# A change to a kernel

A Trainium2 kernel in Tile. Each change is traced through the code before it is run; then its result is given, and at the end why.

## The inputs

From the reference program:

~~~python
D_MODEL = 1024
BATCH = 1
SEQ = 256
DEPTH = 2
GRID_W = 64
CTX_LEN = 256
HEAD_DIM = 64
ROPE_BASE = 10000.0
EPS = 1e-6
NEG_INF = -1e30
Q_BLOCK = 128
MLA_HEADS = 8
MLA_NOPE = 64
MLA_ROPE = 32
MLA_V = 64
MLA_Q_RANK = 256
MLA_KV_RANK = 128
MLA_IN = MLA_Q_RANK + MLA_KV_RANK + MLA_ROPE
NA_HEADS = 8
NA_KR_MAX = 8
NA_KC = 16
NA_CB = 16
NA_KB = 2 * NA_KC
SWA_HEADS = 16
SWA_KV_HEADS = 2
SWA_WINDOW = 128
SWA_BLOCK = 128
D_FF = (-(-8 * D_MODEL // 3) + 255) // 256 * 256
EVEN_IN = MLA_IN + 3 * NA_HEADS * HEAD_DIM
EVEN_OUT = MLA_HEADS * MLA_V + NA_HEADS * HEAD_DIM
ODD_IN = (SWA_HEADS + 2 * SWA_KV_HEADS) * HEAD_DIM
ODD_OUT = SWA_HEADS * HEAD_DIM
N_EVEN = (DEPTH + 1) // 2
N_ODD = DEPTH // 2
GROUP_WIDTH = D_MODEL // 4
N_GROUPS = 5
MIX_WIDTH = N_GROUPS * GROUP_WIDTH
POOL_WINDOWS = (2, 4, 8, 16)
POOL_CH = GROUP_WIDTH // len(POOL_WINDOWS)
CONV_WIDTH = 31
SHORT_CONV_WIDTH = 3
DIFF_HEADS = 4
DIFF_HEAD_DIM = GROUP_WIDTH // (2 * DIFF_HEADS)
MEM_HEADS = 4
def setup_inputs(seed=0):
    out = dict(first_inputs(seed))
    for name, value in second_inputs(seed + 1).items():
        if name != "x":
            out[name + "_2"] = value
    return out
def setup_inputs(seed=0):
    import zlib
    import numpy as np
    out = dict(_drawn_inputs(seed))
    spreads = {}
    factors = {'mla_q_norm': 8.0,
     'mla_kv_norm': 8.0,
     'na_rel_bias': 8.0,
     'swa_sinks': 8.0,
     'conv_ln_g_2': 5.105,
     'conv_ln_b_2': 5.705,
     'diff_qk_norm_2': 6.627,
     'diff_subln_2': 6.081,
     'mem_norm_2': 4.293,
     'mem_qk_norm_2': 3.991,
     'group_norm_2': 2.784,
     'norm_ffn_2': 7.885}
    for name, (base, spread) in spreads.items():
        noise = np.random.default_rng([zlib.crc32(name.encode()), seed]).standard_normal(out[name].shape)
        drawn = base * np.exp(spread * noise) if base else spread * noise
        out[name] = jnp.asarray(drawn.astype(out[name].dtype))
    for name, factor in factors.items():
        out[name] = (out[name] * factor).astype(out[name].dtype)
    return out
~~~

## The kernel

This version passes the check below. Parts that the changes do not touch are left out, as marked.

~~~python
import math
from contextlib import ExitStack
import numpy as np
import concourse.bacc as _bacc
import concourse.bass as bass
import concourse.tile as tile
from concourse import mybir
from concourse.bass_utils import run_bass_kernel_spmd
FT = mybir.dt.float32
FR = mybir.dt.float32r
F16 = mybir.dt.float16
BF = mybir.dt.bfloat16
I32 = mybir.dt.int32
U32 = mybir.dt.uint32
AF = mybir.ActivationFunctionType
OP = mybir.AluOpType
AX = mybir.AxisListType
EPS = 1e-6
BIG = 1e30
DEPTH = 2
DFF = 2816
NFB = DFF // 128
WCH = 1024
POOL_WIN = (2, 4, 8, 16)
CONV_W = 31
CAND = [(a, b) for a in range(16) for b in range(16) if (a + 1) * (b + 1) <= 16]
# ... lines 27 to 37 stand in the diff
MIDK = 10
MQ, MN, MA = 1, 0, 3
NA = 64
GCH = (0, 64, 128)
# ... lines 42 to 44 left out
class Builder:
    def __init__(self, tc, i, out, stop=None):
        self.tc, self.nc, self.i, self.out, self.stop = tc, tc.nc, i, out, stop
        self.nlo = 0
        self.lo_pat = "gv"
    def pool(self, name, bufs=1, **kw):
        return self.tc.tile_pool(name=name, bufs=bufs, **kw)
    def stream(self, src, w=WCH):
        nc = self.nc
        raw = self.wp.tile([128, WCH], FT, name="raw", bufs=3)
        nc.sync.dma_start(raw[:, :w], src)
        hi = self.wp.tile([128, WCH], FR, name="hi", bufs=4)
# ... lines 57 to 62 left out
    def bank(self, tag, dt=FT):
        return self.pp.tile([128, 512], dt, name=tag, tag=tag, bufs=self.psb[tag])
    def mm3(self, out, wh, wl, xh, xl, start, stop):
        mm = self.nc.tensor.matmul
        mm(out, wh, xh, start=start, stop=False)
        mm(out, wh, xl, start=False, stop=False)
        mm(out, wl, xh, start=False, stop=stop)
    def lin(self, src, nblk, xh, xl, xs, T, evac, kc=8, tag="A", m=128, lead=1, first=False, last=0, mid=None, hooks=()):
# ... lines 71 to 102 left out
    def rstd(self, sets, T=256):
        return self.rs2(self.rs1(sets, T))
    def rs1(self, sets, T=256, pre=True):
        nc, V, sp = self.nc, self.nc.vector, self.sp
        nt = T // 128
# ... lines 108 to 112 left out
        for chunks, mat in sets:
            g = mat.shape[-1]
            offs.append((o, g))
            acc = None
            for j, a in enumerate(chunks):
# ... lines 118 to 121 left out
                if pre:
                    acc = sq
                if not pre or j == len(chunks) - 1:
                    for t in range(nt):
                        nc.tensor.matmul(cs[:, t * n + o:t * n + o + g], sq[:, t * 128:t * 128 + 128], mat,
# ... lines 127 to 129 left out
        N = nt * n
        v, y, t_ = self.tiny()
        yf = y.bitcast(FT)[:, :N]
        with self.tc.high_priority(offset=HPO):
            V.tensor_scalar(v[:, :N], cs[:, :N], EPS, None, op0=OP.add)
            self.newton(y[:, :N], v[:, :N], t_[:, :N])
        return yf, offs, n, nt
    def tiny(self):
        return (self.sp.tile([128, 32], FT, name="rs_v", bufs=2), self.sp.tile([128, 32], I32, name="rs_y", bufs=2),
                self.sp.tile([128, 32], FT, name="rs_t", bufs=2))
    def newton(self, y, v, t_):
        V = self.nc.vector
        yf = y.bitcast(FT)
        V.tensor_scalar(y, v.bitcast(I32), 1, None, op0=OP.logical_shift_right)
        V.tensor_scalar(y, y, -1, 0x5F3759DF, op0=OP.mult, op1=OP.add)
        V.tensor_scalar(v, v, -0.5, None, op0=OP.mult)
        for _ in range(3):
            V.tensor_tensor(out=t_, in0=yf, in1=yf, op=OP.mult)
            V.tensor_tensor(out=t_, in0=t_, in1=v, op=OP.mult)
            V.scalar_tensor_tensor(yf, t_, 1.5, yf, op0=OP.add, op1=OP.mult)
    def sums_final(self, X, g1):
        nc, V, sp = self.nc, self.nc.vector, self.sp
        cs = self.bank("C")
        acc = [None, None]
        for k in range(8):
            for j in range(2):
# ... lines 156 to 159 left out
                else:
                    acc[j] = sp.tile([128, 256], FT, name="fm", bufs=2)
                    V.tensor_copy(acc[j], sq)
        for j in range(2):
            for t in range(2):
                nc.tensor.matmul(cs[:, 2 * j + t:2 * j + t + 1], acc[j][:, t * 128:t * 128 + 128], self.c1024,
# ... lines 166 to 168 left out
        with self.tc.high_priority(offset=HPO):
            V.tensor_scalar(v[:, 0:4], cs[:, 0:4], EPS, None, op0=OP.add)
            self.newton(y[:, 0:2], v[:, 0:2], t_[:, 0:2])
            V.tensor_tensor(out=t_[:, 2:4], in0=yf[:, 0:2], in1=yf[:, 0:2], op=OP.mult)
            V.tensor_tensor(out=v[:, 2:4], in0=cs[:, 2:4], in1=t_[:, 2:4], op=OP.mult)
            V.tensor_scalar(v[:, 2:4], v[:, 2:4], EPS, None, op0=OP.add)
# ... lines 175 to 180 stand in the diff
        for k in range(8):
            nc.scalar.activation(uh[:, k], X[:, k], AF.Copy, scale=gain[:, k:k + 1])
            V.scalar_tensor_tensor(ul[:, k], X[:, k], gain[:, k:k + 1], uh[:, k].bitcast(FT),
                                   op0=OP.mult, op1=OP.subtract)
        box = []
        def h1():
            box.append(self.sums(X) if final is None else self.sums_final(X, final))
        def h2():
            box[:] = self.rs2(box[0])
            r = self.sp.tile([128, 256], FT, name="rr", bufs=1)
            nc.scalar.copy(r, box[0])
            box.append(r)
# ... lines 193 to 204 stand in the diff
    def rs2(self, st):
        nc, V, sp = self.nc, self.nc.vector, self.sp
        yf, offs, n, nt = st
        T = nt * 128
        res = []
        bank, used = None, 512
        for o, g in offs:
            if used + T > 512:
                bank, used = self.bank("B"), 0
            for t in range(nt):
                c = t * n + o
                if g == 1:
                    st = yf[:, c:c + 1].to_broadcast([128, 128])
                else:
                    R = sp.tile([128, 128], FT, name="rs_R", bufs=1)
                    V.tensor_copy(R.rearrange("p (g k) -> p g k", g=g),
                                  yf[:, c:c + g, None].to_broadcast([128, g, 128 // g]))
                    st = R
                nc.tensor.matmul(bank[:, used + t * 128:used + t * 128 + 128], st, self.ident, start=True, stop=True)
            res.append(bank[:, used:used + T])
            used += T
        return res
    def split(self, hi, lo, src, he="s", le="v"):
        nc = self.nc
        if he == "s":
            nc.scalar.copy(hi, src)
        else:
            nc.vector.tensor_copy(hi, src)
        e = nc.vector if le == "v" else nc.gpsimd
        e.tensor_tensor(out=lo, in0=src, in1=hi.bitcast(FT), op=OP.subtract)
    def sums(self, X):
        return self.rs1([([X[:, k] for k in range(8)], self.c1024)])
    def norm_mod(self, H, l, b0, xh, xl, vs=None, st=None):
        nc, M = self.nc, self.M
        for v in vs or range(len(H)):
            X = H[v]
            r, = self.rs2(self.sums(X) if st is None else st)
            st = None
            s = slice(v * 256, v * 256 + 256)
            for k in range(8):
                t = self.sp.tile([128, self.SW], FT, name="nt", bufs=3)[:, :256]
# ... lines 246 to 249 left out
    def norm_gain(self, X, gain, xh, xl, T=256, keep=None):
        nc = self.nc
        X = X if isinstance(X, list) else [X[:, k] for k in range(8)]
# ... lines 253 to 255 left out
                t = self.sp.tile([128, self.SW], FT, name="nt", bufs=3)[:, :T]
# ... lines 257 to 273 left out
            X = self.cp.tile([128, 8, 256], FT, name="X")
# ... lines 275 to 302 left out
        self.ident, self.ones256 = self.mats[:, 0:128], self.mats[:, 128:256]
        self.c1024, self.c256, self.c128 = (self.mats[:, j:j + 1] for j in (256, 257, 258))
        self.c64, self.c32 = self.mats[:, 259:261], self.mats[:, 261:265]
        self.M = cp.tile([128, 2, 48, 2], FT, name="M")
    def col(self, name, n=1):
        o = PPO[name]
        return self.PP[:, o:o + n]
# ... lines 310 to 314 left out
    def mods(self, l, n, hooks=()):
        nc = self.nc
        ps = self.bank("B")
        for c in range(4):
            raw = self.wp.tile([128, WCH], FT, name="raw", bufs=3)
# ... lines 320 to 337 left out
            raw = self.wp.tile([128, WCH], FT, name="raw", bufs=3)
# ... lines 339 to 353 left out
        for _ in range(n):
            if self.todo:
                self.mod_cols(*self.todo.pop(0))
    def attend(self, S, nk, scale, V, o, sink=None):
        nc, sp, ap = self.nc, self.sp, self.atp
        st = sp.tile([128, 10], FT, name="st", bufs=4)
# ... lines 360 to 377 left out
        pts = ap.tile([128, 4, 256], FT, name="pts", bufs=2)
# ... lines 379 to 390 left out
        hh = fp.tile([128, NFB, T], FR, name="hh")
        hl = fp.tile([128, NFB, T], FR, name="hl")
        gate = {}
        def evac(n, ps):
            if n % 2 == 0:
                s = self.sp.tile([128, self.SW], FT, name="nt", bufs=3)
                nc.scalar.activation(s[:, :T], ps[:, :T], AF.Silu)
                gate[0] = s
            else:
                f = n // 2
                h = self.sp.tile([128, self.SW], FT, name="nt", bufs=3)
                nc.vector.tensor_tensor(out=h[:, :T], in0=gate[0][:, :T], in1=ps[:, :T], op=OP.mult)
                self.split(hh[:, f], hl[:, f], h[:, :T], he="v")
        return hh, hl, evac
    def swiglu_down(self, l, H, T, hh, hl, mid=None):
# ... lines 406 to 432 left out
    def first(self, X):
        nc, i, tc = self.nc, self.i, self.tc
        with ExitStack() as ctx:
            hp = ctx.enter_context(self.pool("hres"))
            C = hp.tile([128, 8, 256], FT, name="HC")
            H = [X, C]
# ... lines 439 to 447 left out
                xh = fp.tile([128, 8, 512], FR, name="xh")
                xl = fp.tile([128, 8, 512], FR, name="xl")
# ... lines 450 to 464 left out
            self.mkT = kv.tile([128, 2, 256], FT, name="mkT")
            self.mv = kv.tile([128, 2, 256], FT, name="mv")
# ... lines 467 to 469 left out
            self.mh = mp.tile([128, 8, 256], FR, name="mh")
# ... lines 471 to 477 left out
                xh = fp.tile([128, 8, 256], FR, name="xh")
                xl = fp.tile([128, 8, 256], FR, name="xl")
# ... lines 480 to 484 left out
    def start(self, H, xr, xh, xl):
        nc, i, M = self.nc, self.i, self.M
        V = nc.vector
        src = (i["x0"], i["c0"])
# ... lines 489 to 512 left out
        self.lo_pat = "gv"
    def att0(self, H, hp):
        nc, i, tc = self.nc, self.i, self.tc
        with self.pool("att0") as ap:
            self.atp = ap
            xh = ap.tile([128, 8, 512], FR, name="xh")
            xl = ap.tile([128, 8, 512], FR, name="xl")
            nqk = ap.tile([128, 8, 512], FT, name="nqk")
            self.start(H, nqk, xh, xl)
            mq = ap.tile([96, 8, 512], FT, name="mq")
            mk = ap.tile([96, 8, 512], FT, name="mk")
            mv = ap.tile([128, 4, 512], FT, name="mv")
# ... lines 525 to 533 left out
                def ev_q(n, ps):
                    nc.scalar.copy(pq[:, n], ps)
# ... lines 536 to 556 left out
                        t = self.sp.tile([128, self.SW], FT, name="nt", bufs=3)[:, :256]
# ... lines 558 to 610 left out
            with self.pool("att0b") as bp:
                self.atp = bp
                oh = ap.tile([128, 8, 512], FR, name="xh")
                ol = ap.tile([128, 8, 512], FR, name="xl")
# ... lines 615 to 618 left out
                for blk in range(8):
                    for cs, part in ((0, "l"), (256, "c")):
                        po = self.bank("B")
                        for hh in range(2):
                            if blk < 4:
# ... lines 624 to 626 left out
                                V = mv
                            else:
# ... lines 629 to 632 left out
                                V = nv
# ... lines 634 to 636 left out
                                bias = bp.tile([128, 2, 256], FT, name="bias", bufs=2)
# ... lines 638 to 661 left out
                M = self.M
# ... lines 663 to 672 left out
    def att1(self, H, hp):
        nc, i, tc, M = self.nc, self.i, self.tc, self.M
        with self.pool("att1") as ap:
            self.atp = ap
            self.lo_pat = LP1
            xh = ap.tile([128, 8, 512], FR, name="xh")
            xl = ap.tile([128, 8, 512], FR, name="xl")
# ... lines 680 to 711 left out
            def ev_q(n, ps):
                qr = ap.tile([128, 256], FT, name="qr", bufs=2)
                nc.scalar.copy(qr, ps[:, :256])
                rot(q[:, n], qr)
            for a, b in QCUT:
                self.lin(i["w_oq"][a:b], b - a, xh, xl, slice(0, 256), 256, lambda n, ps: ev_q(n + a, ps),
                         lead=1 if a else 3)
                if a == 0:
                    st = self.sums(H[1])
# ... lines 721 to 725 left out
            for b in range(8):
                if b == MEMB:
                    self.memnorm(0, self.mt, self.mh, self.ml)
                po = self.bank("B")
                for g in range(2):
                    ps_ = slice(g * 64, g * 64 + 64)
                    S = []
# ... lines 733 to 754 left out
    def mem_k(self, l, kt, mh, ml, mid=None):
# ... lines 756 to 762 left out
    def mem_v(self, l, mh, ml):
        self.nform(self.i["w_mv"][l], mh, ml, lambda t, ps: self.nc.scalar.copy(self.mv[:, t], ps[:, :256]), "A")
    def nform(self, src, xh, xl, evac, tag):
        nc = self.nc
        mm = nc.tensor.matmul
        ps = [self.bank(tag) for _ in range(2)]
        for c in range(2):
            hi, lo = self.stream(src[c])
            for t in range(2):
                s = slice(t * 128, t * 128 + 128)
                for kk in range(4):
                    k = 4 * c + kk
                    ws = slice(kk * 256, kk * 256 + 256)
                    mm(ps[t][:, :256], xh[:, k, s], hi[:, ws], start=k == 0, stop=False)
                    mm(ps[t][:, :256], xl[:, k, s], hi[:, ws], start=False, stop=False)
                    mm(ps[t][:, :256], xh[:, k, s], lo[:, ws], start=False, stop=k == 7)
        for t in range(2):
            evac(t, ps[t])
    def head_norm(self, items):
        rr = self.rstd([([src], mat) for src, _, mat, _ in items])
        for r, (src, dst, _, gain) in zip(rr, items):
            self.nc.vector.scalar_tensor_tensor(dst, src, gain, r, op0=OP.mult, op1=OP.mult)
# ... lines 785 to 792 stand in the diff
            gain, final = self.col(o + "norm_mix", 8), None
            if l == 0:
                final, g2 = self.col("final_norm", 8), gain
                gain = p.tile([128, 8], FT, name="g12")
                nc.vector.tensor_tensor(out=gain, in0=final, in1=g2, op=OP.mult)
# ... lines 798 to 810 stand in the diff
                    t = self.sp.tile([128, self.SW], FT, name="nt", bufs=3)
                    nc.vector.scalar_tensor_tensor(t, cat[:, 2 * g + b], gn[:, 2 * g + b:2 * g + b + 1], r,
                                                   op0=OP.mult, op1=OP.mult)
                    self.split(ch[:, b], cl[:, b], t)
                W = [self.stream(i["w_out2"][l, 2 * g + b]) for b in range(2)]
                for m in range(4):
                    bank = self.bank("A")
                    for n in (2 * m, 2 * m + 1):
                        s = slice(n * 128, n * 128 + 128)
                        ps = bank[:, (n % 2) * 256:(n % 2) * 256 + 256]
                        for b, (hi, lo) in enumerate(W):
# ... lines 822 to 881 stand in the diff
                self.dump(X)
        self.lo_pat = old
    def lam(self, l, p):
# ... lines 885 to 887 left out
        pr = p.tile([128, 2, 32], FT, name="dlp")
        nc.vector.tensor_tensor(out=pr, in0=dl[:, 0::2], in1=dl[:, 1::2], op=OP.mult)
        s = p.tile([128, 4], FT, name="dls")
        nc.vector.tensor_reduce(out=s[:, 0:2], in_=pr, axis=AX.X, op=OP.add)
        nc.scalar.activation(s[:, 2:4], s[:, 0:2], AF.Exp)
        init = 0.8 - 0.6 * math.exp(-0.3 * l)
        nc.vector.scalar_tensor_tensor(s[:, 0:1], s[:, 2:3], init, s[:, 3:4], op0=OP.add, op1=OP.subtract)
        nc.vector.tensor_scalar(s[:, 1:2], s[:, 0:1], -1.0, None, op0=OP.mult)
        return s[:, 1:2]
    def conformer(self, l, p, hp, cat):
        nc, i = self.nc, self.i
# ... lines 899 to 937 stand in the diff
        dist = p.tile([128, 2, 256], FT, name="dist")
        nc.sync.dma_start(dist, i["dist"])
        scale = 32.0 ** -0.5
        slopes = [2.0 ** (-8.0 * (h + 1) / 4) for h in range(4)]
        sub = p.tile([128, 1], FT, name="sub")
# ... lines 943 to 999 stand in the diff
        pw = p.tile([128, 2, 128], FT, name="plw")
        nc.sync.dma_start(pw, i["pool_w"][l])
        rc = p.tile([128, 2, 256], FT, name="prc")
        nc.sync.dma_start(rc, i["pool_rc"])
        W = 272
        s2 = p.tile([128, 2, W], FT, name="s2")
        s4 = p.tile([128, 2, W], FT, name="s4")
        tt = nc.vector.tensor_tensor
        pl = p.tile([128, 2, 256], FT, name="pl")
        c = slice(8, 264)
        tt(out=s2[:, :, 1:W], in0=up[:, :, 0:W - 1], in1=up[:, :, 1:W], op=OP.add)
        tt(out=s4[:, :, 2:W - 1], in0=s2[:, :, 1:W - 2], in1=s2[:, :, 3:W], op=OP.add)
        tt(out=pl[0:64, 0], in0=s2[0:64, 0, c], in1=rc[0:64, 0], op=OP.mult)
        tt(out=pl[64:128, 0], in0=s4[64:128, 0, c], in1=rc[64:128, 0], op=OP.mult)
        s8 = p.tile([128, W], FT, name="s8")
        tt(out=s8[:, 4:W - 3], in0=s4[:, 1, 2:W - 5], in1=s4[:, 1, 6:W - 1], op=OP.add)
        tt(out=pl[0:64, 1], in0=s8[0:64, c], in1=rc[0:64, 1], op=OP.mult)
        s16 = p.tile([128, 256], FT, name="s16")
        tt(out=s16, in0=s8[:, 4:260], in1=s8[:, 12:268], op=OP.add)
        tt(out=pl[64:128, 1], in0=s16[64:128], in1=rc[64:128, 1], op=OP.mult)
        tt(out=pl, in0=pl, in1=up[:, :, c], op=OP.subtract)
        sc = self.col(o + "pool_scale", 2)
        for b in range(2):
            ps = self.bank("B")
            nc.tensor.matmul(ps[:, :256], pw[:, b], pl[:, b], start=True, stop=True)
            nc.vector.tensor_scalar(cat[:, b], ps[:, :256], sc[:, b:b + 1], None, op0=OP.mult)
    def peer(self, l, X):
        nc, i = self.nc, self.i
        o = f"2{l}"
        old = self.lo_pat
        self.lo_pat = "g"
        mm = nc.tensor.matmul
        with self.pool(f"peer{l}") as p:
            xh = p.tile([128, 8, 256], FR, name="xh")
            xl = p.tile([128, 8, 256], FR, name="xl")
# ... lines 1035 to 1040 left out
            def utile(n):
                hi, lo = self.stream(i["peer_u"][l, n])
                ps = self.bank("B")
# ... lines 1044 to 1047 left out
            with self.pool(f"route{l}") as rp:
                sc = [rp.tile([128, 16, 128], FT, name=f"sc{t}") for t in range(2)]
                subs = {}
                def score(n, q, sub):
                    s = self.bank("C")
                    for t in range(2):
                        mm(s[:, t * 128:t * 128 + 128], q[:, t * 128:t * 128 + 128], sub, start=True, stop=True)
# ... lines 1055 to 1066 stand in the diff
                u = [rp.tile([128, 8, 256], FR, name=n) for n in ("uh", "ul")]
                self.norm_lin(X, self.col(o + "norm_ffn", 8), i["peer_wq"][l, 0:NQ], NQ, u, xh, xl, ev_q)
                self.lin(i["peer_wq"][l, NQ:], 16 - NQ, xh, xl, slice(0, 256), 256, lambda n, ps: ev_q(n + NQ, ps))
                utile(0)
                while pend:
                    score(*pend.pop(0))
                res = [self.route(rp, sc[t]) for t in range(2)]
                for n in range(1, GCH[1]):
                    utile(n)
                    if n == RB:
                        for t in range(2):
                            self.route_end(rp, res[t], t, rt)
            with self.pool(f"vp{l}") as vp:
                acc = [[self.bank("A") for _ in range(2)] for _ in range(2)]
                act.append(vp.tile([128, NSLOT - NA, 256], FT, name="act1"))
# ... lines 1082 to 1140 left out
                if l + 1 < DEPTH:
                    mt = [vp.tile([128, 4, 256], FT, name=f"mt{j}", tag="o1", bufs=2) for j in range(2)]
                    mh = p.tile([128, 8, 256], FR, name="mh", tag="xh")
                    ml = p.tile([128, 8, 256], FR, name="ml", tag="xl")
                    self.memnorm(l + 1, mt, mh, ml)
                for t in range(2):
# ... lines 1147 to 1149 left out
                    for b in range(2):
                        pt = self.bank("C")
                        for k in range(4):
                            nc.tensor.transpose(pt[:, k * 128:k * 128 + 128],
                                                y[:, (4 * b + k) * 128:(4 * b + k) * 128 + 128], self.ident)
                        x = X[:, 4 * b:4 * b + 4, t * 128:t * 128 + 128]
                        nc.vector.tensor_tensor(out=x, in0=pt.rearrange("p (a b) -> p a b", a=4), in1=x, op=OP.add)
                if l + 1 < DEPTH:
                    kt = vp.tile([128, 2, 256], FT, name="kt", tag="oe")
                    self.mem_k(l + 1, kt, mh, ml)
                    self.mem_kn(l + 1, kt)
                    self.mem_v(l + 1, mh, ml)
        self.lo_pat = old
    def route(self, rp, sc):
        nc = self.nc
        V = nc.vector
        tv = rp.tile([128, 16, 16], FT, name="tv")
        ti = rp.tile([128, 16, 16], U32, name="ti")
        tf = rp.tile([128, 16, 16], FT, name="tf")
        def top16(val, idx, src, w):
            tmp = rp.tile([128, 128], FT, name="tmp", bufs=2)[:, :w]
            V.max(val[:, 0:8], src)
            V.max_index(idx[:, 0:8], val[:, 0:8], src)
            V.match_replace(tmp, val[:, 0:8], src, -3.0e38)
            V.max(val[:, 8:16], tmp)
            V.max_index(idx[:, 8:16], val[:, 8:16], tmp)
        for n in range(16):
            top16(tv[:, n], ti[:, n], sc[:, n], 128)
        V.tensor_copy(tf, ti)
        cand = rp.tile([128, 8, NCAND], FT, name="cand")
        cidx = rp.tile([128, 8, NCAND], FT, name="cidx")
# ... lines 1181 to 1215 left out
        be = rp.tile([128, 8, 16], FT, name="be", bufs=2)
        V.tensor_tensor(out=be, in0=bv, in1=bv[:, :, 0:1].to_broadcast([128, 8, 16]), op=OP.subtract)
        return res, be
    def route_end(self, rp, rb, t, rt):
        nc = self.nc
        V = nc.vector
        res, be = rb
        self.tc.keep_in_program_order(nc.scalar.activation(be, be, AF.Exp))
        sm = rp.tile([128, 8], FT, name="sm")
        V.tensor_reduce(out=sm, in_=be, axis=AX.X, op=OP.add)
        V.reciprocal(sm, sm)
        V.scalar_tensor_tensor(res[:, 2], be, GSC, sm[:, :, None].to_broadcast([128, 8, 16]), op0=OP.mult, op1=OP.mult)
        pt = self.bank("C")
# ... lines 1229 to 1231 left out
        with self.tc.high_priority(offset=HPO):
# ... lines 1233 to 1264 left out
    rows, cols = (t // 64).astype(np.float32), (t % 64).astype(np.float32)
    def rope(dim):
        half = dim // 2
# ... lines 1268 to 1275 left out
    r0 = np.zeros((128, 2, 256), np.float32)
# ... lines 1277 to 1279 left out
    r1 = np.stack([np.concatenate([c, c]), np.concatenate([s, s])], 1)
    qc, kc = np.arange(128) % 64, np.arange(256) % 64
    st = np.clip(qc - 8, 0, 48)
# ... lines 1283 to 1286 left out
    dist = np.abs((np.arange(2)[None, :, None] * 128 + p[:, None, None]) - t[None, None, :]).astype(np.float32)
# ... lines 1288 to 1293 left out
def _layout(a):
# ... lines 1295 to 1310 left out
        put(o + "diff_q", np.tile(a["diff_qk_norm_2"][l, 0], 4)[:, None])
        put(o + "diff_k", np.tile(a["diff_qk_norm_2"][l, 1], 4)[:, None])
# ... lines 1313 to 1315 left out
        put(o + "mem_q", np.tile(a["mem_qk_norm_2"][l, 0], 2)[:, None])
# ... lines 1317 to 1343 left out
    hq = np.arange(1024).reshape(16, 64)
    perm = np.concatenate([np.concatenate([hq[b], hq[b + 8]]) for b in range(8)])
# ... lines 1346 to 1351 left out
                          for l in range(DEPTH)])
    d["w_down"] = np.stack([_tblk(a["ffn_w_down"][l]) for l in range(DEPTH)])
    d["memT"] = _tok(a["mem_2"][0])
    d["w_mk"] = np.stack([_tblk(a["w_mem_kv_2"][l][:, :256]) for l in range(DEPTH)])
# ... lines 1356 to 1362 stand in the diff
    d["w_dv"] = np.stack([_nblk(w[l][:, 5 * G:6 * G], 4) for l in range(DEPTH)])
    d["lamb"] = np.broadcast_to(a["diff_lambda_2"][:, None], (DEPTH, 128, 4, 32))
    d["conv_pw"] = np.stack([_tblk(a["conv_pw_2"][l]).reshape(2, 128, 2, 128).transpose(1, 0, 2, 3)
                             for l in range(DEPTH)])
    pw = np.zeros((DEPTH, 128, 2, 128), f)
    for g in range(4):
        s = slice((g % 2) * 64, (g % 2) * 64 + 64)
        pw[:, s, g // 2, s] = a["pool_w_2"][:, g]
    d["pool_w"] = pw
# ... lines 1372 to 1387 left out
~~~

## The check

Each version is built for the chip and then run in the instruction-level simulator with its race detector on. The run must end, and the outputs must be finite and agree with the reference within bounds. A version can fail by a data race, a semaphore race, a deadlock, NaN or inf, wrong values, a read of memory that it has not written, or a refusal by the build. The simulator fills memory that was never written with NaN and refuses most reads of bytes that still belong to an earlier tile. Tile gives a tile its slot at its first write; tiles of one tag take their slots in the order in which the code first writes them, while other ready work may be reordered; a deadlock over slots is found when the kernel is built. The race detector takes semaphore waits and drains, with what follows from them, as order. Queue order serves between TensorE's matmuls and transposes, except in the row-tile case below; on another engine it does not order a compute instruction's write after an earlier compute instruction's read, whatever the distance. It also counts as data races, when nothing orders them, two engines on one PSUM bank and 32-partition quadrant, reads included; two matmuls from different row tiles of one tiling mode into one bank and quadrant; and two Pool instructions in which different Q7 cores both read or both write the same 16 partitions, the cores being counted from each operand's start partition. A wait on an engine's compute instruction covers its earlier compute instructions. Most reads of SBUF or PSUM bytes last written under another tensor's name are refused, padding included.

## Change 1, to the kernel above

~~~diff
--- before.py
+++ after.py
@@ -27,11 +27,14 @@
 NCAND = len(CAND)
 GSC = 2.0 ** 14
 NSLOT = 90
-GORD = (3, 4, 0, 1, 2)
+SEQ = ("qk hq dv hn cg mv d0 mq d1 mh mn up d2 sa d3 sb cv po r0 r3 dh dn r2 m0 g0 g3 m1 g2 cm cn r4 g4 r1 g1").split()
+NM = 8
 PTAPS = 0
 HPO = 2000
 NL = 2, 6
-NQ = 4
+LPM = "gv"
+NQ = 7
+XLP = "vv"
 MEMB = 2
 LP1 = "gv"
 QCUT = (0, 2), (2, 5), (5, 8)
@@ -175,6 +178,11 @@
             self.newton(y[:, 2:4], v[:, 2:4], t_[:, 2:4])
             V.tensor_tensor(out=yf[:, 2:4], in0=yf[:, 2:4], in1=yf[:, 0:2], op=OP.mult)
         return yf, [(2, 1), (0, 1)], 1, 2
+    def scaled(self, dst, ps, r):
+        if r is None:
+            self.nc.scalar.copy(dst, ps)
+        else:
+            self.nc.vector.tensor_tensor(out=dst, in0=ps, in1=r, op=OP.mult)
     def norm_lin(self, X, gain, src, n, u, xh, xl, evac, final=None):
         nc, V = self.nc, self.nc.vector
         uh, ul = u
@@ -193,12 +201,10 @@
             for k in range(8):
                 t = self.sp.tile([128, self.SW], FT, name="nt", bufs=3)[:, :256]
                 V.scalar_tensor_tensor(t, X[:, k], gain[:, k:k + 1], box[0], op0=OP.mult, op1=OP.mult)
-                self.split(xh[:, k], xl[:, k], t, le="g" if k % 2 else "v")
+                self.split(xh[:, k], xl[:, k], t, le=XLP[k % 2])
         def ev(j, ps):
-            t = self.sp.tile([128, self.SW], FT, name="nt", bufs=3)[:, :256]
-            V.tensor_tensor(out=t, in0=ps[:, :256], in1=box[-1], op=OP.mult)
-            evac(j, t)
-        self.lin(src, n, uh, ul, slice(0, 256), 256, ev, lead=n, hooks={NL[0]: h1, NL[1]: h2})
+            evac(j, ps[:, :256], box[-1])
+        self.lin(src, n, uh, ul, slice(0, 256), 256, ev, lead=4, hooks={NL[0]: h1, NL[1]: h2})
         if final is not None:
             for k in range(8):
                 V.scalar_tensor_tensor(X[:, k], X[:, k], final[:, k:k + 1], box[1], op0=OP.mult, op1=OP.mult)
@@ -785,8 +791,7 @@
     def mixer(self, l, X):
         nc, i = self.nc, self.i
         o = f"2{l}"
-        full = slice(0, 256)
-        old, self.lo_pat = self.lo_pat, "gv"
+        old, self.lo_pat = self.lo_pat, LPM
         with self.pool(f"mix{l}") as p, ExitStack() as late:
             xh = p.tile([128, 8, 256], FR, name="xh")
             xl = p.tile([128, 8, 256], FR, name="xl")
@@ -798,13 +803,71 @@
             cat = p.tile([128, 10, 256], FT, name="cat")
             lam = self.lam(l, p)
             gn = self.col(o + "group_norm", 10)
-            def lin(a, b, ev):
-                self.lin(i["w_in2"][l, a:b], b - a, xh, xl, full, 256, lambda n, ps: ev(n, ps[:, :256]),
-                         lead=1)
+            hp = p.tile([128, 2, 256 + CONV_W - 1], FT, name="hp")
+            nc.gpsimd.memset(hp, 0.0)
+            sg = p.tile([128, 2, 256], FT, name="sg")
+            half = CONV_W // 2
+            qk = p.tile([128, 4, 256], FT, name="qk")
+            qkn = p.tile([128, 4, 256], FT, name="qkn")
+            dv = p.tile([128, 2, 256], FT, name="dv")
+            mqt = p.tile([128, 2, 256], FT, name="mqt")
+            mqn = p.tile([128, 2, 256], FT, name="mqn")
+            up = p.tile([128, 2, 256 + 16], FT, name="up")
+            nc.gpsimd.memset(up, 0.0)
+            zp = p.tile([128, 2, 258], FT, name="zp")
+            nc.gpsimd.memset(zp, 0.0)
+            cg = p.tile([128, 2, 256], FT, name="cg")
+            st = {}
+            def ev_in(n, ps, r=None):
+                if n < 4:
+                    self.scaled(qk[:, n], ps, r)
+                elif n < 8:
+                    if r is not None:
+                        t = self.sp.tile([128, self.SW], FT, name="nt", bufs=3)[:, :256]
+                        self.scaled(t, ps, r)
+                        ps = t
+                    if n < 6:
+                        nc.scalar.activation(sg[:, n - 4], ps, AF.Sigmoid)
+                    else:
+                        nc.vector.tensor_tensor(out=hp[:, n - 6, half:half + 256], in0=sg[:, n - 6], in1=ps,
+                                                op=OP.mult)
+                elif n < 10:
+                    nc.scalar.copy(mqt[:, n - 8], ps)
+                elif n < 12:
+                    nc.scalar.copy(up[:, n - 10, 8:264], ps)
+                else:
+                    b = n % 2
+                    if n < 14:
+                        nc.scalar.copy(cg[:, b], ps)
+                    elif n < 16:
+                        nc.vector.tensor_tensor(out=zp[:, b, 1:257], in0=cg[:, b], in1=ps, op=OP.mult)
+                    else:
+                        y = p.tile([128, 256], FT, name="scy", bufs=2)
+                        w = self.col(o + "sconv", 6)
+                        nc.vector.tensor_scalar(y, zp[:, b, 0:256], w[:, 3 * b:3 * b + 1], None, op0=OP.mult)
+                        for t in (1, 2):
+                            nc.vector.scalar_tensor_tensor(y, zp[:, b, t:t + 256], w[:, 3 * b + t:3 * b + t + 1], y,
+                                                           op0=OP.mult, op1=OP.add)
+                        nc.vector.tensor_tensor(out=cat[:, 6 + b], in0=y, in1=ps, op=OP.mult)
+            def lin(a, b):
+                self.lin(i["w_in2"][l, a:b], b - a, xh, xl, slice(0, 256), 256,
+                         lambda n, ps: ev_in(a + n, ps[:, :256]))
+            with self.pool(f"mixu{l}") as pu:
+                u = [pu.tile([128, 8, 256], FR, name=n) for n in ("uh", "ul")]
+                self.norm_lin(X, gain, i["w_in2"][l, 0:NM], NM, u, xh, xl, ev_in, final)
+            q = self.atp = late.enter_context(self.pool(f"mixq{l}"))
+            D, dnorm = self.diff(l, q, qkn, dv, lam, cat)
+            cf = self.conformer(l, q, hp, cat)
+            def heads1(k, items):
+                st[k] = self.rs1([([src], mat) for src, _, mat, _ in items]), items
+            def heads2(k):
+                h, items = st.pop(k)
+                for r, (src, dst, _, gain) in zip(self.rs2(h), items):
+                    nc.vector.scalar_tensor_tensor(dst, src, gain, r, op0=OP.mult, op1=OP.mult)
+            def group1(g):
+                st[g] = self.rs1([([cat[:, 2 * g], cat[:, 2 * g + 1]], self.c256)])
             def group(g):
-                if self.stop == f"cat{l}":
-                    return
-                r, = self.rstd([([cat[:, 2 * g], cat[:, 2 * g + 1]], self.c256)])
+                r, = self.rs2(st.pop(g))
                 ch = q.tile([128, 2, 256], FR, name="ch", bufs=2)
                 cl = q.tile([128, 2, 256], FR, name="cl", bufs=2)
                 for b in range(2):
@@ -822,60 +885,36 @@
                             self.mm3(ps, hi[:, s], lo[:, s], ch[:, b], cl[:, b], b == 0, b == 1)
                     x = X[:, 2 * m:2 * m + 2].rearrange("p a b -> p (a b)")
                     nc.vector.tensor_tensor(out=x, in0=bank, in1=x, op=OP.add)
-            hp = p.tile([128, 2, 256 + CONV_W - 1], FT, name="hp")
-            nc.gpsimd.memset(hp, 0.0)
-            sg = p.tile([128, 2, 256], FT, name="sg")
-            half = CONV_W // 2
-            def ev_conv(n, ps):
-                if n < 2:
-                    nc.scalar.activation(sg[:, n], ps, AF.Sigmoid)
-                else:
-                    nc.vector.tensor_tensor(out=hp[:, n - 2, half:half + 256], in0=sg[:, n - 2], in1=ps, op=OP.mult)
-            with self.pool(f"mixu{l}") as up:
-                u = [up.tile([128, 8, 256], FR, name=n) for n in ("uh", "ul")]
-                self.norm_lin(X, gain, i["w_in2"][l, 0:4], 4, u, xh, xl, ev_conv, final)
+            def mem_v():
                 if l == 0:
                     self.mem_v(0, self.mh, self.ml)
                     self.memctx.close()
-            q = self.atp = late.enter_context(self.pool(f"mixq{l}"))
-            qk = p.tile([128, 4, 256], FT, name="qk")
-            qkn = p.tile([128, 4, 256], FT, name="qkn")
-            lin(4, 8, lambda n, ps: nc.scalar.copy(qk[:, n], ps))
-            self.head_norm([(qk[:, n], qkn[:, n], self.c32, self.col(o + ("diff_q" if n < 2 else "diff_k")))
-                            for n in range(4)])
-            dv = p.tile([128, 2, 256], FT, name="dv")
-            self.nform(i["w_dv"][l], xh, xl, lambda t, ps: nc.scalar.copy(dv[:, t], ps[:, :256]), "A")
-            mqt = p.tile([128, 2, 256], FT, name="mqt")
-            mqn = p.tile([128, 2, 256], FT, name="mqn")
-            lin(8, 10, lambda n, ps: nc.scalar.copy(mqt[:, n], ps))
-            self.head_norm([(mqt[:, n], mqn[:, n], self.c64, self.col(o + "mem_q")) for n in range(2)])
-            up = p.tile([128, 2, 256 + 16], FT, name="up")
-            nc.gpsimd.memset(up, 0.0)
-            lin(10, 12, lambda n, ps: nc.scalar.copy(up[:, n, 8:264], ps))
-            zp = p.tile([128, 2, 258], FT, name="zp")
-            nc.gpsimd.memset(zp, 0.0)
-            cg = p.tile([128, 2, 256], FT, name="cg")
-            def ev_sc(n, ps):
-                b = n % 2
-                if n < 2:
-                    nc.scalar.copy(cg[:, b], ps)
-                elif n < 4:
-                    nc.vector.tensor_tensor(out=zp[:, b, 1:257], in0=cg[:, b], in1=ps, op=OP.mult)
-                else:
-                    y = p.tile([128, 256], FT, name="scy", bufs=2)
-                    w = self.col(o + "sconv", 6)
-                    nc.vector.tensor_scalar(y, zp[:, b, 0:256], w[:, 3 * b:3 * b + 1], None, op0=OP.mult)
-                    for t in (1, 2):
-                        nc.vector.scalar_tensor_tensor(y, zp[:, b, t:t + 256], w[:, 3 * b + t:3 * b + t + 1], y,
-                                                       op0=OP.mult, op1=OP.add)
-                    nc.vector.tensor_tensor(out=cat[:, 6 + b], in0=y, in1=ps, op=OP.mult)
-            lin(12, 18, ev_sc)
-            self.diff(l, q, qkn, dv, lam, cat)
-            self.conformer(l, q, hp, cat)
-            self.memattn(l, q, mqn, cat)
-            self.pooling(l, q, up, cat)
-            for g in GORD:
-                group(g)
+            steps = {
+                "qk": lambda: None,
+                "hq": lambda: heads1("hq", [(qk[:, n], qkn[:, n], self.c32,
+                                             self.col(o + ("diff_q" if n < 2 else "diff_k"))) for n in range(4)]),
+                "hn": lambda: heads2("hq"),
+                "dv": lambda: self.nform(i["w_dv"][l], xh, xl, lambda t, ps: nc.scalar.copy(dv[:, t], ps[:, :256]),
+                                         "A"),
+                "cg": lambda: lin(NM, 8) if NM < 8 else None,
+                "mq": lambda: lin(8, 10), "up": lambda: lin(10, 12), "sa": lambda: lin(12, 15),
+                "sb": lambda: lin(15, 18),
+                "mh": lambda: heads1("mh", [(mqt[:, n], mqn[:, n], self.c64, self.col(o + "mem_q"))
+                                            for n in range(2)]),
+                "mn": lambda: heads2("mh"), "mv": mem_v,
+                "dh": lambda: heads1("dh", dnorm), "dn": lambda: heads2("dh"),
+                "cv": cf[0], "cm": cf[1], "cn": cf[2],
+                "po": lambda: self.pooling(l, q, up, cat),
+            }
+            for k in range(4):
+                steps[f"d{k}"] = lambda k=k: D(k)
+            for k in range(2):
+                steps[f"m{k}"] = lambda k=k: self.memattn(k, mqn, cat)
+            for g in range(5):
+                steps[f"r{g}"] = lambda g=g: group1(g)
+                steps[f"g{g}"] = lambda g=g: group(g)
+            for k in SEQ:
+                steps[k]()
             if self.stop == f"cat{l}":
                 nc.sync.dma_start(self.out, cat)
             if self.stop == f"xm{l}":
@@ -899,39 +938,45 @@
         o = f"2{l}"
         w = self.col(o + "conv", 2 * CONV_W)
         acc = p.tile([128, 2, 256], FT, name="cacc")
-        for b in range(2):
-            c = b * CONV_W
-            part = None
-            for t in range(CONV_W - PTAPS, CONV_W):
-                pr = p.tile([128, 256], FT, name="cpr", bufs=3)
-                nc.scalar.activation(pr, hp[:, b, t:t + 256], AF.Copy, scale=w[:, c + t:c + t + 1])
+        st = []
+        def taps():
+            for b in range(2):
+                c = b * CONV_W
+                part = None
+                for t in range(CONV_W - PTAPS, CONV_W):
+                    pr = p.tile([128, 256], FT, name="cpr", bufs=3)
+                    nc.scalar.activation(pr, hp[:, b, t:t + 256], AF.Copy, scale=w[:, c + t:c + t + 1])
+                    if part is not None:
+                        nc.gpsimd.tensor_tensor(out=pr, in0=pr, in1=part, op=OP.add)
+                    part = pr
+                nc.vector.tensor_scalar(acc[:, b], hp[:, b, 0:256], w[:, c:c + 1], None, op0=OP.mult)
+                for t in range(1, CONV_W - PTAPS):
+                    nc.vector.scalar_tensor_tensor(acc[:, b], hp[:, b, t:t + 256], w[:, c + t:c + t + 1], acc[:, b],
+                                                   op0=OP.mult, op1=OP.add)
                 if part is not None:
-                    nc.gpsimd.tensor_tensor(out=pr, in0=pr, in1=part, op=OP.add)
-                part = pr
-            nc.vector.tensor_scalar(acc[:, b], hp[:, b, 0:256], w[:, c:c + 1], None, op0=OP.mult)
-            for t in range(1, CONV_W - PTAPS):
-                nc.vector.scalar_tensor_tensor(acc[:, b], hp[:, b, t:t + 256], w[:, c + t:c + t + 1], acc[:, b],
-                                               op0=OP.mult, op1=OP.add)
-            if part is not None:
-                nc.vector.tensor_tensor(out=acc[:, b], in0=acc[:, b], in1=part, op=OP.add)
-        pw = p.tile([128, 2, 2, 128], FT, name="pw")
-        nc.sync.dma_start(pw, i["conv_pw"][l])
-        ps = self.bank("C")
-        for b in range(2):
-            nc.tensor.matmul(ps[:, :256], self.ones256, acc[:, b], start=b == 0, stop=b == 1)
-        for b in range(2):
-            nc.vector.tensor_tensor(out=acc[:, b], in0=acc[:, b], in1=ps[:, :256], op=OP.subtract)
-        r, = self.rstd([([acc[:, 0], acc[:, 1]], self.c256)])
-        y = p.tile([128, 2, 256], FT, name="cy")
-        g, b_ = self.col(o + "ln_g", 2), self.col(o + "ln_b", 2)
-        for b in range(2):
-            nc.vector.tensor_tensor(out=acc[:, b], in0=acc[:, b], in1=r, op=OP.mult)
-            nc.scalar.activation(y[:, b], acc[:, b], AF.Silu, bias=b_[:, b:b + 1], scale=g[:, b:b + 1])
-        for n in range(2):
-            ps = self.bank("B")
-            for k in range(2):
-                nc.tensor.matmul(ps[:, :256], pw[:, n, k], y[:, k], start=k == 0, stop=k == 1)
-            nc.scalar.copy(cat[:, 2 + n], ps[:, :256])
+                    nc.vector.tensor_tensor(out=acc[:, b], in0=acc[:, b], in1=part, op=OP.add)
+        def mean():
+            ps = self.bank("C")
+            for b in range(2):
+                nc.tensor.matmul(ps[:, :256], self.ones256, acc[:, b], start=b == 0, stop=b == 1)
+            for b in range(2):
+                nc.vector.tensor_tensor(out=acc[:, b], in0=acc[:, b], in1=ps[:, :256], op=OP.subtract)
+            st.append(self.rs1([([acc[:, 0], acc[:, 1]], self.c256)]))
+        def tail():
+            r, = self.rs2(st[0])
+            pw = p.tile([128, 2, 2, 128], FT, name="pw")
+            nc.sync.dma_start(pw, i["conv_pw"][l])
+            y = p.tile([128, 2, 256], FT, name="cy")
+            g, b_ = self.col(o + "ln_g", 2), self.col(o + "ln_b", 2)
+            for b in range(2):
+                nc.vector.tensor_tensor(out=acc[:, b], in0=acc[:, b], in1=r, op=OP.mult)
+                nc.scalar.activation(y[:, b], acc[:, b], AF.Silu, bias=b_[:, b:b + 1], scale=g[:, b:b + 1])
+            for n in range(2):
+                ps = self.bank("B")
+                for k in range(2):
+                    nc.tensor.matmul(ps[:, :256], pw[:, n, k], y[:, k], start=k == 0, stop=k == 1)
+                nc.scalar.copy(cat[:, 2 + n], ps[:, :256])
+        return taps, mean, tail
     def diff(self, l, p, qkn, dv, lam, cat):
         nc, i = self.nc, self.i
         o = f"2{l}"
@@ -943,57 +988,58 @@
         init = 0.8 - 0.6 * math.exp(-0.3 * l)
         nc.vector.tensor_scalar(sub, self.col(o + "subln"), 1.0 - init, None, op0=OP.mult)
         ot = p.tile([128, 2, 256], FT, name="dot")
-        for b in range(2):
-            po = self.bank("B")
-            for hh in range(2):
-                h = 2 * b + hh
-                hs = slice(32 * h, 32 * h + 32)
-                a = p.tile([128, 2, 256], FT, name="da", bufs=2)
+        po = {}
+        def head(h):
+            b, hh = divmod(h, 2)
+            hs = slice(32 * h, 32 * h + 32)
+            if hh == 0:
+                po[b] = self.bank("B")
+            a = p.tile([128, 2, 256], FT, name="da", bufs=2)
+            for q in range(2):
+                S = self.bank("A")
+                for j in range(2):
+                    nc.tensor.matmul(S[:, j * 256:j * 256 + 256], qkn[hs, j, q * 128:q * 128 + 128],
+                                     qkn[hs, 2 + j], start=True, stop=True)
+                e = p.tile([128, 2, 256], FT, name="de", bufs=2)
+                st = self.sp.tile([128, 10], FT, name="st", bufs=4)
+                nc.vector.scalar_tensor_tensor(e, dist[:, q, None, :].to_broadcast([128, 2, 256]),
+                                               -slopes[h] / scale, S.rearrange("p (a b) -> p a b", a=2),
+                                               op0=OP.mult, op1=OP.add)
+                nc.vector.reduce_max(st[:, 0:2], e, axis=AX.X)
+                nc.vector.tensor_scalar(st[:, 2:4], st[:, 0:2], -scale, None, op0=OP.mult)
+                for j in range(2):
+                    nc.scalar.activation(e[:, j], e[:, j], AF.Exp, bias=st[:, 2 + j:3 + j], scale=scale,
+                                         accum_out=st[:, 4 + j:5 + j])
+                nc.vector.reciprocal(st[:, 6:8], st[:, 4:6])
+                nc.vector.tensor_scalar(e[:, 1], e[:, 1], st[:, 7:8], lam, op0=OP.mult, op1=OP.mult)
+                nc.vector.scalar_tensor_tensor(a[:, q], e[:, 0], st[:, 6:7], e[:, 1], op0=OP.mult, op1=OP.add)
+            pt = self.bank("C")
+            for k in range(2):
                 for q in range(2):
-                    S = self.bank("A")
-                    for j in range(2):
-                        nc.tensor.matmul(S[:, j * 256:j * 256 + 256], qkn[hs, j, q * 128:q * 128 + 128],
-                                         qkn[hs, 2 + j], start=True, stop=True)
-                    e = p.tile([128, 2, 256], FT, name="de", bufs=2)
-                    st = self.sp.tile([128, 10], FT, name="st", bufs=4)
-                    nc.vector.scalar_tensor_tensor(e, dist[:, q, None, :].to_broadcast([128, 2, 256]),
-                                                   -slopes[h] / scale, S.rearrange("p (a b) -> p a b", a=2),
-                                                   op0=OP.mult, op1=OP.add)
-                    nc.vector.reduce_max(st[:, 0:2], e, axis=AX.X)
-                    nc.vector.tensor_scalar(st[:, 2:4], st[:, 0:2], -scale, None, op0=OP.mult)
-                    for j in range(2):
-                        nc.scalar.activation(e[:, j], e[:, j], AF.Exp, bias=st[:, 2 + j:3 + j], scale=scale,
-                                             accum_out=st[:, 4 + j:5 + j])
-                    nc.vector.reciprocal(st[:, 6:8], st[:, 4:6])
-                    nc.vector.tensor_scalar(e[:, 1], e[:, 1], st[:, 7:8], lam, op0=OP.mult, op1=OP.mult)
-                    nc.vector.scalar_tensor_tensor(a[:, q], e[:, 0], st[:, 6:7], e[:, 1], op0=OP.mult, op1=OP.add)
-                pt = self.bank("C")
-                for k in range(2):
-                    for q in range(2):
-                        nc.tensor.transpose(pt[:, k * 256 + q * 128:k * 256 + q * 128 + 128],
-                                            a[:, q, k * 128:k * 128 + 128], self.ident)
-                pts = p.tile([128, 2, 256], FT, name="dpt", bufs=2)
-                nc.scalar.copy(pts.rearrange("p a b -> p (a b)"), pt)
-                for k in range(2):
-                    nc.tensor.matmul(po[hh * 64:hh * 64 + 64, :256], dv[:, k, h * 64:h * 64 + 64], pts[:, k],
-                                     start=k == 0, stop=k == 1)
-            nc.scalar.copy(ot[:, b], po[:, :256])
-        self.head_norm([(ot[:, b], cat[:, 4 + b], self.c64, sub) for b in range(2)])
-    def memattn(self, l, p, mqn, cat):
+                    nc.tensor.transpose(pt[:, k * 256 + q * 128:k * 256 + q * 128 + 128],
+                                        a[:, q, k * 128:k * 128 + 128], self.ident)
+            pts = p.tile([128, 2, 256], FT, name="dpt", bufs=2)
+            nc.scalar.copy(pts.rearrange("p a b -> p (a b)"), pt)
+            for k in range(2):
+                nc.tensor.matmul(po[b][hh * 64:hh * 64 + 64, :256], dv[:, k, h * 64:h * 64 + 64], pts[:, k],
+                                 start=k == 0, stop=k == 1)
+            if hh:
+                nc.scalar.copy(ot[:, b], po[b][:, :256])
+        return head, [(ot[:, b], cat[:, 4 + b], self.c64, sub) for b in range(2)]
+    def memattn(self, b, mqn, cat):
         nc = self.nc
-        for b in range(2):
-            po = self.bank("B")
-            for hh in range(2):
-                hs = slice(hh * 64, hh * 64 + 64)
-                h = 2 * b + hh
-                S = []
-                sb = self.bank("A")
-                for q in range(2):
-                    nc.tensor.matmul(sb[:, q * 256:q * 256 + 256], mqn[hs, b, q * 128:q * 128 + 128],
-                                     self.mkT[hs, b], start=True, stop=True)
-                    S.append(sb[:, q * 256:q * 256 + 256])
-                self.attend(S, 2, 0.125, lambda k, h=h: self.mv[:, k, h * 64:h * 64 + 64], po[hs, :256])
-            nc.scalar.copy(cat[:, 8 + b], po[:, :256])
+        po = self.bank("B")
+        for hh in range(2):
+            hs = slice(hh * 64, hh * 64 + 64)
+            h = 2 * b + hh
+            S = []
+            sb = self.bank("A")
+            for q in range(2):
+                nc.tensor.matmul(sb[:, q * 256:q * 256 + 256], mqn[hs, b, q * 128:q * 128 + 128],
+                                 self.mkT[hs, b], start=True, stop=True)
+                S.append(sb[:, q * 256:q * 256 + 256])
+            self.attend(S, 2, 0.125, lambda k, h=h: self.mv[:, k, h * 64:h * 64 + 64], po[hs, :256])
+        nc.scalar.copy(cat[:, 8 + b], po[:, :256])
     def pooling(self, l, p, up, cat):
         nc, i = self.nc, self.i
         o = f"2{l}"
@@ -1055,12 +1101,12 @@
                     for t in range(2):
                         nc.vector.tensor_copy(sc[t][:, n], s[:, t * 128:t * 128 + 128])
                 pend = []
-                def ev_q(n, ps):
+                def ev_q(n, ps, r=None):
                     if n % 4 == 0:
                         subs[0] = rp.tile([128, 4, 128], FT, name="sub", bufs=2)
                         nc.sync.dma_start(subs[0], i["subk"][l, :, n:n + 4])
                     q = rp.tile([128, 256], FT, name="q", bufs=2)
-                    nc.scalar.copy(q, ps[:, :256])
+                    self.scaled(q, ps[:, :256], r)
                     pend.append((n, q, subs[0][:, n % 4]))
                     if n > 0:
                         score(*pend.pop(0))
@@ -1356,7 +1402,7 @@
     d["w_mv"] = np.stack([_nblk(a["w_mem_kv_2"][l][:, 256:], 4) for l in range(DEPTH)])
     w = a["w_in_2"]
     G = 256
-    cols = np.concatenate([np.arange(2 * G, 3 * G), np.arange(G, 2 * G), np.arange(3 * G, 5 * G),
+    cols = np.concatenate([np.arange(3 * G, 5 * G), np.arange(2 * G, 3 * G), np.arange(G, 2 * G),
                            np.arange(9 * G, 10 * G), np.arange(0, G), np.arange(8 * G, 9 * G),
                            np.arange(6 * G, 7 * G), np.arange(7 * G, 8 * G)])
     d["w_in2"] = np.stack([_tblk(w[l][:, cols]) for l in range(DEPTH)])
~~~

### Trace

1. The hunks, in order.
 - Constants: `GORD` goes. `SEQ`, `NM = 8`, `LPM`, `NQ = 7` and `XLP` arrive.
 - `scaled`: ScalarE copy, or VectorE product, out of PSUM.
 - `norm_lin`: `xl` split on VectorE; `ev` passes raw PSUM plus `box[-1]`; `lead=4`.
 - `mixer`: tiles of `p` are created early; one `ev_in`; `rs1` and `rs2` are called apart; steps run in the order of `SEQ`; `mixq` opens before `memctx.close()`.
 - `conformer`: split into `taps`, `mean`, `tail`.
 - `diff`: `head(h)` plus a norm list, with `po[b]` of tag B kept over two calls.
 - `memattn`: one block per call.
 - `peer`: `ev_q` takes `r`. `_layout`: `cols` reordered.

2. Do the columns match `ev_in`? With G=256, a block of 128 columns gives two per G. Blocks 0-3 are 3G..5G (q,k), 4-5 are 2G..3G (gate), 6-7 are G..2G (value), 8-9 are 9G (memory q), 10-11 are 0..G (pool), 12-13 are 8G, 14-15 are 6G, 16-17 are 7G.
 In the old order the gate had 0-1, the value 2-3, qk 4-7 and the rest the same. `ev_in` sends n<4 to `qk`, 4-5 to Sigmoid into `sg[:, 0..1]`, 6-7 to `hp`, 12-13 to `cg`, 14-15 to `zp`, 16-17 to the taps. All agree.

3. `norm_lin` with n=8 and `lead=4`: is `box[-1]` the SBUF copy `rr` when `ev` first runs? Hooks sit at 2 and 6. The passing call had n=4 and still needed hook 6, so the key is not a block number below n. The body of `lin` is left out, so the exact moment cannot be shown. `box[1]` stays in a B bank until the `final` loop; between, `ev_in` allocates no bank at all and `ev_q` only C through `score`. No third B bank is asked for there.

4. `scaled` operands: `in0=ps` lies in PSUM, `in1=r` is `rr` in SBUF. The Trainium skill's PSUM page allows VectorE one tensor input from PSUM, so this is legal. For n=4..7 the product lands in an `nt` tile before Sigmoid or the multiply into `hp`. `hp` was cleared by `nc.gpsimd.memset(hp, 0.0)` and Tile orders that overlap.

5. `peer`, NQ=7: n=0 loads `sub` 0-3, n=4 loads 4-7, n=6 is the last in the first call; n=7 comes through `n + NQ` and uses `subs[0][:, 3]` of the same tile; n=8 and n=12 load again. `q` has two slots: at n, q(n) is written while q(n-1) is pending, then `score(*pend.pop(0))` frees it. At n=15 the `while pend` loop takes the last. Two live at most, so it closes.

6. `diff` split: `po[0]` is taken in d0 and finished in d1, with only `mq` between (tag A through `lin`). `po[1]` spans d2, `sa`, d3, again only tag A between. Within a head the sequence is the former one. `memattn(k, mqn, cat)` uses `self.atp`, set to `q` earlier. `late` closures `k=k`, `g=g` bind values properly. `taps` leaves `acc` for `mean`, and `st[0]` is read by `tail` after `mean` appended it.

7. Space: `mixq` now opens while the memory pool with `mh` (8 KiB) and `ml` is still held for l=0. Many pools are left out, so no total can be formed. This remains a risk only.

8. Now the split norms. `rs1` returns `yf = y.bitcast(FT)[:, :N]`, a view of `y`, from `tiny`: `self.sp.tile([128, 32], I32, name="rs_y", bufs=2)`. Formerly, in the mixer steps, `rstd` ran `rs2` right after `rs1`. Now `rs2` comes later, and it is the last reader: `st = yf[:, c:c + 1].to_broadcast([128, 128])` goes straight into the matmul. A `rs_y` slot is thus held from the r-step to the g-step. Are two slots enough?
 Count over `SEQ`:
 - hq: takes one; hn reads it. One live, then none.
 - mh, mn: the same.
 - r0: `group1(0)` takes Y1 (live: Y1).
 - r3: takes Y2 (live: Y1, Y2).
 - dh: `heads1("dh", dnorm)` takes Y3. Both slots are held: Y1 until g0, Y2 until g3.
 - dn: reads Y3.
 - r2: takes Y4.
 - m0, g0 (reads Y1), g3 (reads Y2).

9. Could the scheduler avoid the shortage by running g0's `rs2` ahead of dh? That matmul's inputs, Y1 and `ident`, are ready after r0. Its output is `self.bank("B")`. Tiles of one tag are first written in code order. B tiles after r3 are: dn's bank from `rs2`, m0's `po`, then g0's bank.
 Dn's bank is first written by a matmul whose stationary operand is `rs_R`, filled by `V.tensor_copy(R..., yf[:, c:c + g, None]...)` because `c64` has g=2, and that `yf` is Y3. So g0's bank may be written only after dn's bank, dn's bank only after Y3, and Y3 only after Y1 is released by g0's matmul. That is a cycle. Y2 is no way out: g3's B bank comes after g0's.

10. Does anything printed free Y1 sooner? `st[g]` keeps the tuple with the view, and no copy of it is made; `rs_v` and `rs_t` are dead after `newton`, but `rs_y` is not. `tiny` is untouched by the diff. The hidden lines of `rs1` precede `v, y, t_ = self.tiny()`, so they do not alter which tile is returned. `high_priority` changes rank, not slot count. The cycle holds on every schedule.

11. Remaining places: cm holds its own `rs_y` until cn with nothing taken between. Then r4, g4 and r1, g1 pair up. Those add nothing.

12. Weighing: the column order, evacuation and PSUM uses close. Space and the hidden `lin` stay unproven. The `rs_y` cycle Y1 to g0 to B order to dn to Y3 to Y1 is certain from printed lines, and it is met when the slots are assigned. The forecast is a deadlock over slots, reported at build.

Verdict before the run: it deadlocks (chance of passing: 5 in 100).

### Result

The version deadlocked.

~~~text
DeadlockException: Deadlock detected!
Tile rs_y_10564 (needed by I-10567, InstTensorScalarPtr from kernel.py::146) is waiting for a slot of tag 'rs_y' (without tag= or offset=, a tile's tag is its name) of pool 'small2' (bufs=2); all of that tag's slots are held by rs_y_10515, rs_y_10539.
Tile hi_10887 (needed by I-10888, InstTensorCopy from kernel.py::60) is waiting for a slot of tag 'hi' (without tag= or offset=, a tile's tag is its name) of pool 'weights' (bufs=4); all of that tag's slots are held by hi_10679, hi_10685, hi_10760, hi_10766.
Tile raw_11043 (needed by I-11044, InstDMACopy from kernel.py::58) is waiting for a slot of tag 'raw' (without tag= or offset=, a tile's tag is its name) of pool 'weights' (bufs=3); all of that tag's slots are held by raw_10885, raw_10891, raw_11037.
If the tiles on a line above must be live at the same time, raise bufs= for their tag or give some of them another tag.
  line 1429, in kernel: with tile.TileContext(nc) as tc:
~~~

## Trying a fix

Steps 8 and 9 found it: Y1 and Y2 are likely rs_y_10515 and rs_y_10539, and dh's Y3 is the waiting rs_y_10564, against bufs=2. The hi and raw waits likely follow from it. `SEQ` needs three live slots, at dh and again at r2, so `tiny` must supply three.

~~~diff
--- before.py
+++ after.py
@@ -139,5 +139,5 @@
         return yf, offs, n, nt
     def tiny(self):
-        return (self.sp.tile([128, 32], FT, name="rs_v", bufs=2), self.sp.tile([128, 32], I32, name="rs_y", bufs=2),
+        return (self.sp.tile([128, 32], FT, name="rs_v", bufs=2), self.sp.tile([128, 32], I32, name="rs_y", bufs=3),
                 self.sp.tile([128, 32], FT, name="rs_t", bufs=2))
     def newton(self, y, v, t_):
~~~

With three slots, dh gets the free one, dn releases it, and r2 takes it while Y1 and Y2 wait for g0 and g3. The live count never passes three, and dn's B bank no longer depends on g0. `rs_v` and `rs_t` end inside `newton`. The cost is 128 bytes per partition in `small2`, whose total is not printed. A hidden fault in the reordered steps or in left-out `lin` lines is the remaining risk. Chance of passing: 86 in 100.

The patched version was refused by the build.

~~~text
ValueError: Not enough space for pool "route0" with 55.28125 kb per partition, max_allocated=0 in MemoryType.SB. There was 55.21875 kb per partition left
  Pool allocated at kernel.py:1094
  line 1430, in kernel: Builder(tc, aps, out).run()
  line 270, in run: with ExitStack() as ctx:
~~~

### A second try, on top of the first

The first try's patch fell short on space: the build now stops at the space for `route0`, so the third `rs_y` slot is not yet tested against the deadlock. `route0` needs 55.28125 kb and finds 55.21875, so 0.0625 kb, or 64 bytes, is missing. The added slot of `[128, 32]` I32 takes 32 x 4 = 128 bytes per partition of `small2`, likely held while `route0` opens. Before it, 55.34375 kb would have been left, enough by 64 bytes. With `SEQ` left as it is, this repair must return at least 64 bytes and keep three `rs_y` slots, since `SEQ` holds three. `rs_t` is the place: `newton` writes it after `yf` exists and reads it last there, so one slot suffices and gives back 128 bytes. `rs_y` cannot shrink: `hq` likely fills 2 x 4 x 4 = 32 columns.

~~~diff
--- before.py
+++ after.py
@@ -140,5 +140,5 @@
     def tiny(self):
         return (self.sp.tile([128, 32], FT, name="rs_v", bufs=2), self.sp.tile([128, 32], I32, name="rs_y", bufs=3),
-                self.sp.tile([128, 32], FT, name="rs_t", bufs=2))
+                self.sp.tile([128, 32], FT, name="rs_t", bufs=1))
     def newton(self, y, v, t_):
         V = self.nc.vector
~~~

`small2` returns to the total with which the first version reached the scheduler, so `route0` should fit with 64 bytes to spare. A single `rs_t` slot brings no cycle: it is taken after `rs_y` is held, and released by the same chain of VectorE instructions. Three `rs_y` slots cover dh and r2. A fault at run time that the deadlock hid, or a left-out user of `tiny`, remains possible. Chance of passing: 87 in 100.

The patched version passed the check.

The run confirms that three `rs_y` slots end the deadlock and that one `rs_t` slot makes room for `route0`; the patched version was not run on a chip. The patch cures the fault for the check and keeps `SEQ` whole. It gives up the overlap of two calls on `rs_t`. What `hq` fills and when `small2` is held were guesses at left-out lines. `SEQ` is another printed place to mend: with `dh dn` moved before `r0`, and `r2` moved after `g0`, it would hold at most two `rs_y` tiles at once. No run shown here tried that order.

## Why change 1 failed

The deciding rule is the stated slot rule: a tile takes its slot at its first write, and tiles of one tag are first written in code order. Before the change, the mixer's `group` and `head_norm` called `rstd`, which ran `rs2` right after `rs1`, so each `rs_y` was read out before the next was asked for.

The first try showed a second rule: every slot counts in its pool's size, and a later pool must fit in what is left.

On a chip. The build stops while the instructions are being ordered, so no program exists and nothing reaches a chip.

The trace in hindsight. The forecast was right, and by the true cause. Step 8 decided it by counting live `rs_y` tiles over `SEQ`. Step 9 ruled out an escape through the order of B tiles, and step 10 ruled out an earlier release.

Steps 3 and 7 left doubts on left-out lines: the body of `lin`, and the space total. The patched version keeps both the `norm_lin` call and the early opening of `mixq`, so neither fails in the check there. Space did decide the first try, but at `route0` and through the added slot.

To carry over. When a helper that makes and consumes a tile is split into two calls placed apart in a step list, count the live tiles of each tag at every step against `bufs`. Then check whether the releasing reader is itself held back by the order of another tag. Before adding a slot, check that the pools opened later still fit.
